# A change to a kernel

A Trainium2 kernel in raw Bass. Each change is traced through the code before it is run; then its result is given, and at the end why.

## The inputs

From the reference program:

~~~python
D_MODEL = 1024
BATCH = 1
SEQ = 512
DEPTH = 2
DEC_BATCH = 8
DEC_SEQ = 4
PAST_LEN = 2048
PAGE_SIZE = 128
F32 = jnp.float32
BRANCH_WIDTH = D_MODEL // 2
N_BRANCH = 4
A_HEAD_DIM = 64
A_HEADS = BRANCH_WIDTH // A_HEAD_DIM
A_KV_HEADS = A_HEADS // 2
IDX_HEADS = 8
IDX_DIM = 64
TOPK_MAX = 256
Q_BLOCK = 128
R_HEADS = 4
R_DK = BRANCH_WIDTH // R_HEADS
R_DV = BRANCH_WIDTH // R_HEADS
R_CHUNK = 128
ROPE_BASE = 10000.0
H_HEADS = 4
H_DK = 128
H_DV = BRANCH_WIDTH // H_HEADS
H_CHUNK = 64
MIN_FORGET = 1e-30
M_HEAD_DIM = 64
M_HEADS = BRANCH_WIDTH // M_HEAD_DIM
M_INNER = M_HEADS * M_HEAD_DIM
M_GROUPS = 2
M_STATE = 128
M_CONV = 4
M_CHUNK = 128
M_CONV_DIM = M_INNER + 2 * M_GROUPS * M_STATE
D_FF = -(-8 * D_MODEL // (3 * 256)) * 256
RMS_EPS = 1e-6
GN_EPS = 1e-6
MASK_VALUE = -1e30
SPLIT_POINTS = tuple(sum(SPLIT_SIZES[:i + 1]) for i in range(len(SPLIT_SIZES) - 1))
D_IN = sum(SPLIT_SIZES)
kernel_name = 'hybrid_dsa_retnet_hgrn2_mamba2_step'
~~~

The reference program's inputs, by name, type and shape:

~~~text
x_prompt: float32 [1, 512, 1024]
x_sample: float32 [8, 4, 1024]
cache_k: float32 [2, 160, 128, 4, 64]
cache_v: float32 [2, 160, 128, 4, 64]
cache_kidx: float32 [2, 160, 128, 64]
state_ret: float32 [2, 8, 4, 128, 128]
state_hgrn: float32 [2, 8, 4, 128, 128]
state_ssm: float32 [2, 8, 8, 64, 128]
state_conv: float32 [2, 8, 3, 1024]
page_table: int32 [8, 16]
norm1_g: float32 [2, 1024]
w_in: float32 [2, 1024, 11344]
q_norm_g: float32 [2, 64]
k_norm_g: float32 [2, 64]
lb_param: float32 [2, 512]
hgrn_norm_g: float32 [2, 128]
A_log: float32 [2, 8]
dt_bias: float32 [2, 8]
D_skip: float32 [2, 8]
conv_w: float32 [2, 4, 1024]
conv_b: float32 [2, 1024]
ssm_norm_g: float32 [2, 512]
w_branch: float32 [2, 4, 512, 1024]
w_out: float32 [2, 1024, 1024]
norm2_g: float32 [2, 1024]
w_gu: float32 [2, 1024, 5632]
w_down: float32 [2, 2816, 1024]
~~~

## The kernel

This version passes the check below. Parts that the changes do not touch are left out, as marked.

~~~python
from contextlib import ExitStack
import numpy as np
import concourse.bass as bass
from concourse import mybir
ALU = mybir.AluOpType
ACT = mybir.ActivationFunctionType
F32 = mybir.dt.float32
I32 = mybir.dt.int32
AX = mybir.AxisListType.X
P = 128
DM = 1024
SEQ = 512
# ... lines 13 to 17 left out
T = SEQ + NS
# ... lines 19 to 22 left out
KC = DM // P
# ... lines 24 to 30 left out
A_Q, A_K, A_V, A_IQ, A_IK, A_IW = 0, 512, 768, 1024, 1536, 1600
R_Q, C_Q, M_Z, M_X, M_DT, GATES = 1608, 3656, 5704, 6216, 7240, 7248
# ... lines 33 to 44 left out
def constants():
# ... lines 46 to 96 left out
    rep = np.zeros((NS, 2, 4, 8, TS))
    for b in range(NB):
        for tq in range(TS):
            rep[b * TS + tq, b // 4, b % 4, :, tq] = 1
    put("rep", rep)
    r = np.arange(P)
    wsel = np.zeros((P, 2, NB, TS))
    for g in range(2):
        wsel[r, g, 4 * g + r // 32, r % TS] = 1
    put("wsel", wsel)
    put("sum4", r[:, None] % NS == t[None])
    put("block", r[:, None] % 32)
    put("hsel", (r[:, None] // TS) % 8 == np.arange(8)[None])
# ... lines 110 to 116 stand in the diff
        sems, stage_sems, stage_stack = {}, {}, [None]
        def S(name):
            if name in LAYER_SEMS:
                if name not in sems:
                    sems[name] = es.enter_context(nc.semaphore(name))
                return sems[name]
            if name not in stage_sems:
                stage_sems[name] = stage_stack[0].enter_context(nc.semaphore(name))
            return stage_sems[name]
        def part(run, *args):
            with ExitStack() as stack:
                stage_stack[0] = stack
                run(*args)
# ... lines 130 to 139 left out
            shape = list(u.shape)
            shape[axis] = n
            return u.broadcast_to(shape)
        xT_ = sb("xT", KC * T)
        hT_ = sb("hT", KC * T)
        brT_ = sb("branchT", 16 * T)
        ring_ = sb("ring", 2 * KC * 512)
        cst = sb("cst", NCONST)
        lbt = sb("lb_both", 2 * 512)
        par = sb("layer_params", 2112)
        rows_at = es.enter_context(nc.sbuf_tensor("rows_at", [P, NB * 4], I32))
        stage = sb("stage", 4 * 512)
        arena = sb("arena", AN)
# ... lines 153 to 158 stand in the diff
        brT = brT_[:, :].rearrange("p (c t) -> p c t", c=16)
        slot = [ring_[:, i * 4096:(i + 1) * 4096] for i in range(2)]
        def K(name):
            return cst[:, C[name][0]:C[name][0] + C[name][1]]
# ... lines 163 to 168 stand in the diff
        class Arena:
            def __init__(self, t, at=0, end=None):
                self.t, self.at, self.end = t, at, end
            def take(self, *dims):
                n = int(np.prod(dims))
                a = self.t[:, self.at:self.at + n]
                self.at += n
                assert self.end is None or self.at <= self.end, self.at
                if len(dims) == 1:
                    return a
                names = "abcd"[:len(dims)]
                return a.rearrange(f"p ({' '.join(names)}) -> p {' '.join(names)}",
# ... lines 181 to 187 left out
        lb, oml = pa.take(512), pa.take(512)
        class Chain:
            def __init__(self, name):
                self.sem, self.n = S(name), 0
            def link(self, eng, ins):
                ins.then_inc(self.sem, 1)
                self.n += 1
                eng.wait_ge(self.sem, self.n)
        vch, ach = Chain("dve_step"), Chain("act_step")
        jobs = [("aq", A_Q, 512), ("akv", A_K, 512), ("iq", A_IQ, 512), ("ikiw", A_IK, 72)]
        jobs += [(f"r{i}", R_Q + 512 * i, 512) for i in range(4)]
        jobs += [(f"c{i}", C_Q + 512 * i, 512) for i in range(4)]
# ... lines 200 to 206 stand in the diff
        J = {name: i for i, (name, _, _) in enumerate(jobs)}
        issued = [0]
        def slot3(j):
            return slot[j % 2].rearrange("p (c n) -> p c n", c=KC)
        def stream(sp, upto, l):
            for j in range(issued[0], min(upto, len(jobs))):
                name, at, w = jobs[j]
                if j >= 2:
                    if jobs[j - 2][0][:2] == "dn":
                        sp.wait_ge(S("down_job_done"), j - 2 - J["dn00"] + 1)
                    else:
                        sp.wait_ge(S("proj_ready"), END[jobs[j - 2][0]])
                dst = slot3(j)
                lay = bass.ds(l, 1)
                if name[:2] == "wb":
                    src = inp["w_branch"][lay, at[0]].rearrange("o (c p) n -> p (o c) n", p=P)[:, :, at[1] * 512:at[1] * 512 + 512]
                    sp.dma_start(dst[:, 0:4, :], src).then_inc(S(f"weights_in{j % 2}"), 16)
                elif name[:2] == "wo":
                    src = inp["w_out"][lay].rearrange("o (c p) n -> p (o c) n", p=P)[:, :, at * 512:at * 512 + 512]
                    sp.dma_start(dst, src).then_inc(S(f"weights_in{j % 2}"), 16)
                elif name[:2] == "gu":
                    src = inp["w_gu"][lay].rearrange("o (c p) (u n) -> p u (o c) n", p=P, u=2)
                    for u in range(2):
                        sp.dma_start(dst[:, :, u * 256:u * 256 + 256],
                                     src[:, u, :, at * 256:at * 256 + 256]).then_inc(S(f"weights_in{j % 2}"), 16)
                elif name[:2] == "dn":
                    n = min(8, FC - 8 * at[1])
                    src = inp["w_down"][lay].rearrange("o (c p) n -> p (o c) n", p=P)[:, at[1] * 8:at[1] * 8 + n, at[0] * 512:at[0] * 512 + 512]
                    sp.dma_start(dst[:, 0:n, :], src).then_inc(S(f"weights_in{j % 2}"), 16)
                else:
                    src = inp["w_in"][lay].rearrange("o (c p) n -> p (o c) n", p=P)[:, :, at:at + w]
                    sp.dma_start(dst[:, :, 0:w], src).then_inc(S(f"weights_in{j % 2}"), 16)
            issued[0] = max(issued[0], upto)
        def arrived(pe, j):
            n = sum(32 if jobs[i][0][:2] == "gu" else 16 for i in range(j % 2, j + 1, 2))
# ... lines 242 to 244 left out
        table = []
        END = {}
        for name, _, _ in jobs:
            if name[:2] == "dn":
                continue
            if name[:2] == "gu":
                for col in (0, 256, 128, 384):
                    table += [(name, False, col, half, KC, "dve" if col >= 256 else "act") for half in range(2)]
            elif name[:2] in ("ga", "wb", "wo", "iq", "xb"):
                by = "dve" if name[:2] in ("wb", "wo") else "act"
                table += [(name, False, dc * P, half, 4 if name[:2] == "wb" else KC, by) for dc in range(4) for half in range(2)]
            else:
                table += [(name, True, tt, 0, KC, "act") for tt in range(5)]
            END[name] = len(table)
        starts = [0]
        for row in table:
            starts.append(starts[-1] + row[4])
        def in_strips(k):
            name, natural, at, _, _, _ = table[k]
            return natural and at == NT and jobs[J[name]][2] == 512
        def taken_by(k):
            return "taken_" + table[k][5], sum(1 for row in table[:k + 1] if row[5] == table[k][5])
        def product(pe, k, c):
            name, natural, at, half, kn, _ = table[k]
            j = J[name]
            if c == 0:
                if k == 0 or table[k - 1][0] != name:
                    arrived(pe, j)
                    if name == "wo0":
                        pe.wait_ge(S("merged"), 48)
                if k >= 2:
                    sem, n = taken_by(k - 2)
                    pe.wait_ge(S(sem), n)
            if k == 0:
                pe.wait_ge(S("h_ready"), c + 1)
            if name == "gu0" and table[k - 1][0] != name:
                pe.wait_ge(S("h_ready"), KC + c + 1)
            bank = ps[6 + k % 2]
            if natural:
                t0, m = tiles[at]
                w = jobs[j][2]
                if in_strips(k):
                    for x in range(4):
                        mm = pe.matmul(bank[x * NS:x * NS + NS, 0:P], hT[:, c, t0:t0 + m], slot3(j)[:, c, x * P:x * P + P],
                                       start=(c == 0), stop=(c == kn - 1))
                else:
                    mm = pe.matmul(bank[0:m, 0:w], hT[:, c, t0:t0 + m], slot3(j)[:, c, 0:w], start=(c == 0), stop=(c == kn - 1))
            else:
                if name[:2] == "wb":
                    src = brT[:, 4 * jobs[j][1][0] + c, half * HALF:half * HALF + HALF]
                elif name[:2] == "wo":
                    src = mg[:, c, half * HALF:half * HALF + HALF]
                else:
                    src = hT[:, c, half * HALF:half * HALF + HALF]
                mm = pe.matmul(bank[:, 0:HALF], slot3(j)[:, c, at:at + P], src, start=(c == 0), stop=(c == kn - 1))
# ... lines 300 to 302 left out
        def take_act(act, k):
            name, natural, at, half, _, by = table[k]
# ... lines 305 to 307 left out
            bank = ps[6 + k % 2]
            t = slice(half * HALF, half * HALF + HALF)
            if natural:
                t0, m = tiles[at]
            if name == "aq" and in_strips(k):
                for x in range(4):
                    ins = act.activation(keep_at["qn"][0:m, at, x * P:x * P + P], bank[x * NS:x * NS + NS, 0:P], ACT.Copy)
            elif name == "akv" and in_strips(k):
                for x in range(4):
                    dst = keep_at["kn" if x < 2 else "vn"][0:m, at, x % 2 * P:x % 2 * P + P]
                    ins = act.activation(dst, bank[x * NS:x * NS + NS, 0:P], ACT.Copy)
            elif name == "aq":
                ins = act.activation(keep_at["qn"][0:m, at, :], bank[0:m, :], ACT.Copy)
            elif name == "akv":
                act.activation(keep_at["kn"][0:m, at, :], bank[0:m, 0:256], ACT.Copy)
                ins = act.activation(keep_at["vn"][0:m, at, :], bank[0:m, 256:512], ACT.Copy)
            elif name == "iq":
                ins = act.activation(keep_at["iqT"][:, at // P, t], bank[:, 0:HALF], ACT.Copy)
            elif name == "ikiw":
                for u in range(2):
# ... lines 328 to 337 stand in the diff
                i, n = spills[0] % 4, spills[0] // 4
                if n:
                    act.wait_ge(S(f"spilled{i}"), 16 * n)
                st = stage[:, i * 512:i * 512 + 512]
                if name[:3] == "xbc":
                    c = 4 * int(name[3]) + at // P
                    ins = act.activation(st[:, 0:HALF], bank[:, 0:HALF], ACT.Copy)
                    dst, src = (spill_x[c * P:c * P + P, t], st[:, 0:HALF])
                elif name == "dt":
                    ins = act.activation(st[0:m, 0:8], bank[0:m, 0:8], ACT.Copy)
                    dst, src = (spill_dt[t0:t0 + m, :], st[0:m, 0:8])
                else:
                    row = 8 if name == "z" else int(name[1]) + (4 if name[0] == "c" else 0)
                    if in_strips(k):
                        ins = act.activation(st[:, 0:P], bank[:, 0:P], ACT.Copy)
                        dst, src = (spill[row, t0:t0 + m, :].rearrange("t (x n) -> x t n", x=4), st[:, 0:P])
                    else:
                        ins = act.activation(st[0:m, :], bank[0:m, :], ACT.Copy)
                        dst, src = (spill[row, t0:t0 + m, :], st[0:m, :])
                spills[0] += 1
                ins.then_inc(S("taken_act"), 1)
                act.wait_ge(S("taken_act"), taken_by(k)[1])
                act.dma_start(dst, src).then_inc(S(f"spilled{i}"), 16)
                return
            ins.then_inc(S("taken_act"), 1)
        merges = [0]
        def take_dve(dve, k):
            name, natural, at, half, _, by = table[k]
            if by != "dve":
                return
            dve.wait_ge(S("proj_ready"), k + 1)
            bank = ps[6 + k % 2]
# ... lines 370 to 389 stand in the diff
                dve.wait_ge(S("taken_act"), taken_by(gate)[1])
                n = 2 * jobs[J[name]][1] + (at - 256) // P
                dve.tensor_tensor(ff_ref[0][:, n, t], bank[:, 0:HALF], sg[:, (at - 256) // P, t], ALU.mult).then_inc(S("taken_dve"), 1)
        done = {"pe": 0, "act": 0, "dve": 0}
        ff_ref = [None]
        def fill_to(who, eng, upto):
            if who == "pe":
                for x in range(done["pe"], upto):
                    k = max(i for i in range(len(table)) if starts[i] <= x)
                    product(eng, k, x - starts[k])
                done["pe"] = max(done["pe"], upto)
                return
            k = max(i for i in range(len(table)) if starts[i] < max(upto, 1))
            take_to(who, eng, k - 1)
        def take_to(who, eng, upto):
# ... lines 405 to 411 stand in the diff
            done[who] = max(done[who], upto)
        def finish_to(who, eng, name):
            if who == "pe":
                fill_to("pe", eng, starts[END[name]])
            else:
                take_to(who, eng, END[name])
        class Share:
            def __init__(self, last, weights):
                self.a = {w: starts_at[0] for w in ("pe", "act", "dve")}
                self.a0, self.b = starts_at[0], starts[END[last]]
                self.cum = np.cumsum(weights) / np.sum(weights)
                self.p = {"pe": 0, "act": 0, "dve": 0}
                self.last = last
                starts_at[0] = self.b
            def point(self, who, eng):
                x = self.a0 + int(round((self.b - self.a0) * self.cum[self.p[who]]))
                self.p[who] += 1
                fill_to(who, eng, x)
            def end(self, who, eng):
                assert self.p[who] in (0, len(self.cum)) or who == "dve", (who, self.p[who], len(self.cum))
                finish_to(who, eng, self.last)
        starts_at = [0]
        def prologue():
            ar = Arena(arena, 0, AN)
            xnat = ar.take(5, DM)
            with nc.Block() as block:
# ... lines 438 to 449 left out
                def _(pe):
                    pe.wait_ge(S("consts_in"), 16)
                    pe.wait_ge(S("x_in"), 32)
                    for c in range(KC):
                        if c >= 2:
                            pe.wait_ge(S("x_taken"), c - 1)
                        for tt, (t0, m) in enumerate(tiles):
                            dst = ps[c % 2][:, t0:t0 + m] if m == P else ps[2 + c % 2][:, 0:m]
                            mm = pe.transpose(dst, xnat[0:m, tt, c * P:c * P + P], ident[0:m, 0:m])
                        mm.then_inc(S("x_turned"), 1)
                @block.scalar
                def _(act):
                    for c in range(KC):
                        act.wait_ge(S("x_turned"), c + 1)
                        act.activation(xT[:, c, 0:SEQ], ps[c % 2][:, :], ACT.Copy)
                        act.activation(xT[:, c, SEQ:T], ps[2 + c % 2][:, 0:NS], ACT.Copy).then_inc(S("x_taken"), 1)
# ... lines 466 to 490 left out
                sp.sem_clear(S("dve_step"))
        vch.n = 0
        rstd = brT_[:, 0:T]
        def rms_dve(dve, gain, with_params, l):
            for c in range(KC):
                dve.tensor_tensor(hT[:, c, :], xT[:, c, :], xT[:, c, :], ALU.mult).then_inc(S("sq_ready"), 1)
# ... lines 497 to 501 left out
            for c in range(KC):
                dve.scalar_tensor_tensor(hT[:, c, :], xT[:, c, :], gain[:, c:c + 1], rstd, ALU.mult, ALU.mult).then_inc(S("h_ready"), 1)
        def rms_pe(pe):
            for c in range(KC):
                pe.wait_ge(S("sq_ready"), c + 1)
                for half in range(2):
                    mm = pe.matmul(ps[half][:, 0:HALF], ones, hT[:, c, half * HALF:half * HALF + HALF], start=(c == 0), stop=(c == KC - 1))
            mm.then_inc(S("sq_summed"), 1)
        def rms_act(act):
            act.wait_ge(S("sq_summed"), 1)
            act.activation(rstd[:, 0:HALF], ps[0][:, 0:HALF], ACT.Ln, bias=eps, scale=1.0 / DM)
            ach.link(act, act.activation(rstd[:, HALF:T], ps[1][:, 0:HALF], ACT.Ln, bias=eps, scale=1.0 / DM))
            act.activation(rstd, rstd, ACT.Exp, scale=-0.5).then_inc(S("rstd_ready"), 1)
        def load_params(sp, l):
# ... lines 516 to 527 left out
            for dst, name in ((gq, "q_norm_g"), (gk, "k_norm_g"), (ghg, "hgrn_norm_g"), (dtb, "dt_bias"),
                              (alog, "A_log"), (dskip, "D_skip"), (gssm, "ssm_norm_g")):
                sp.dma_start(dst, row(name)).then_inc(S("params_in"), 16)
        def stage_a(l):
# ... lines 532 to 537 left out
            idx_at = ar.at
            ikT = ar.take(T)
            iqT = ar.take(4, T)
            keep = ar.at
            k2T = ar.take(4, T)
            kn = ar.take(5, 256)
            ikd = ar.take(5, 2, 64)
            qn = ar.take(5, 512)
            tmp = Arena(brT_, 4 * T, 16 * T).take(5, 512)
            kdup = ar.take(5, 4, 2, 64)
            ssq, ssk = ar.take(5 * 8), ar.take(5 * 4)
            with nc.Block() as block:
                @block.sync
# ... lines 551 to 556 stand in the diff
                    rms_dve(dve, g1, True, l)
                @block.gpsimd
                def _(pool):
                    for a in (qn, kn, vn, iwn):
                        ins = pool.memset(a[:, 4, :], 1.0)
                    ins = pool.memset(ikd[:, 4, :, :], 1.0)
                    ins.then_inc(S("a_padded"), 1)
                @block.tensor
                def _(pe):
                    rms_pe(pe)
                    finish_to("pe", pe, "ikiw")
                @block.scalar
                def _(act):
# ... lines 570 to 573 left out
            done["dve"] = END["ikiw"]
            starts_at[0] = starts[END["ikiw"]]
            share = Share("r0", [6, 12] + [1.2] * 10)
            with nc.Block() as block:
# ... lines 578 to 592 left out
                def _(act):
# ... lines 594 to 598 left out
                    for g in range(10):
                        act.wait_ge(S("a_turned"), g + 1)
                        if g < 9:
                            dst = qT[:, g] if g < 4 else k2T[:, g - 4] if g < 8 else ikT
                            act.activation(dst[:, 0:SEQ], ps[g % 2][:, :], ACT.Copy)
                            ins = act.activation(dst[:, SEQ:T], ps[2 + g % 2][:, 0:NS], ACT.Copy)
# ... lines 605 to 610 left out
                def _(pe):
# ... lines 612 to 614 left out
                    for g in range(10):
# ... lines 616 to 625 left out
                        for i, (t0, m) in enumerate(tiles):
# ... lines 627 to 632 left out
                            dst = ps[g % 2][:, t0:t0 + m] if m == P else ps[2 + g % 2][:, 0:m]
                            mm = pe.transpose(dst, src, ident[0:m, 0:m])
# ... lines 635 to 657 left out
            weights = []
            for i in range(NT):
                weights += [1] * 8 + [(1, 18, 25, 34)[i]] + [1] * 18
            share = Share("r3", weights)
            with nc.Block() as block:
                @block.sync
                def _(sp):
                    stream(sp, J["r3"] + 3, l)
# ... lines 666 to 800 left out
        def stage_a_sample(l, idx_at, keep, vn, kTs, iwn, qT, ikT, iqT):
# ... lines 802 to 825 left out
            def gather(pool, dst, name, b, c, sem):
                src = inp[name].rearrange("l n (k x) g d -> (l n k) (x g d)" if name != "cache_kidx" else "l n (k x) d -> (l n k) (x d)", x=4)
                at = bass.IndirectOffsetOnAxis(ap=rows_at[:, b * 4 + c:b * 4 + c + 1], axis=0)
                pool.indirect_dma_start(dst, None, src, at, bounds_check=n_rows - 1).then_inc(S(sem), 16)
# ... lines 830 to 834 left out
            share = Share("dt", [1.2] * 16 + [2.6] * 32 + [6, 8] + [4] + [1] * 16 + [3] + [1] * 16)
            with nc.Block() as block:
                @block.sync
                def _(sp):
                    stream(sp, J["dt"] + 3, l)
# ... lines 840 to 1041 left out
                def _(dve):
# ... lines 1043 to 1072 left out
                    for g in range(2):
                        for c in range(5):
# ... lines 1075 to 1077 left out
                            dst, add = St[:, g, c * 512:c * 512 + w], ps[4 + u % 2][:, 0:w]
                            if c < 4:
                                dst, add = dst.rearrange("r (x p) -> r x p", x=4), add.rearrange("r (p x) -> r x p", x=4)
                            dve.tensor_tensor(dst, dst, add, ALU.add).then_inc(S("bias_added"), 1)
# ... lines 1082 to 1093 left out
        GAMMA = [1.0 - 2.0 ** (-5 - h) for h in range(4)]
        def stage_retention(l):
            lay = bass.ds(l, 1)
            ar = Arena(arena, 0, ANB)
            inputs = ar.take(2, 4, 512)
            q, k, v, g = ((lambda i, n=n: inputs[:, i % 2, n]) for n in range(4))
            S0 = ar.take(NB, 4, P)
            Sp = ar.take(4, P)
            t1, t2 = ar.take(512), ar.take(512)
            sm = ar.take(2, 4)
            qm = ar.take(NB, NS)
            sc = Arena(brT_, 8 * T, 16 * T)
            qT, kT, A = sc.take(4 * P), sc.take(4 * P), sc.take(4 * P)
# ... lines 1107 to 1114 stand in the diff
                    def turn(i):
                        m = tiles[i][1]
                        pe.wait_ge(S("b_qk_ready"), i + 1)
                        for bank, src in ((ps[0], qr), (ps[1], kr)):
                            for h in range(4):
                                mm = pe.transpose(bank[:, h * m:h * m + m], src[0:m, h * P:h * P + P], ident[0:m, 0:m])
                        mm.then_inc(S("b_turned"), 1)
                    share.point("pe", pe)
                    turn(0)
                    for i, (t0, m) in enumerate(tiles):
                        last = i == 4
                        share.point("pe", pe)
                        pe.wait_ge(S("b_turn_taken"), i + 1)
# ... lines 1128 to 1169 left out
                def _(act):
                    def gate(i):
# ... lines 1172 to 1180 left out
                    gate(0)
                    take_turned(0)
                    for i, (t0, m) in enumerate(tiles):
                        share.point("act", act)
                        if i < 4:
                            gate(i + 1)
# ... lines 1187 to 1199 left out
                def _(dve):
                    hv = lambda a, m: a[0:m, :].rearrange("p (h d) -> p h d", h=4)
                    L = vch.link
                    def rotate(i):
# ... lines 1204 to 1209 left out
                        for src, dst in ((q, qr), (k, kr)):
                            x1, x2 = hv(src(i), m)[:, :, 0:64], hv(src(i), m)[:, :, 64:128]
                            y1, y2 = hv(dst, m)[:, :, 0:64], hv(dst, m)[:, :, 64:128]
# ... lines 1213 to 1278 left out
                def _(sp):
                    for w in range(4):
                        sp.wait_ge(S(f"spilled{w}"), 16 * 5)
                    for i, (t0, m) in enumerate(tiles):
# ... lines 1283 to 1289 left out
                        if i >= 2:
                            stream(sp, min(job0 + i - 1, job0 + 2), l)
# ... lines 1292 to 1294 left out
                    sp.dma_start(inputs[:, 1], spill[4:8, 0:P, :].rearrange("j t n -> t j n")).then_inc(S("next_tile_in"), 16)
                    sp.wait_ge(S("b_prompt_state"), 1)
                    sp.dma_start(out["ret_prompt"][lay].rearrange("o b h d e -> d (o b h) e"), Sp).then_inc(S("ret_stored"), 16)
                    stream(sp, job0 + 4, l)
                    sp.wait_ge(S("b_state_new"), 8)
                    sp.dma_start(out["ret_sample"][lay].rearrange("o b h d e -> d (o b h) e"), S0.rearrange("p b h e -> p (b h) e")).then_inc(S("ret_stored"), 16)
        def stage_hgrn(l):
# ... lines 1302 to 1309 left out
            dec = ar.take(NB, 4)
            sf = ar.take(512)
            qm = ar.take(NB, NS)
            sc = Arena(brT_, 12 * T, 16 * T)
            qT, kT0, A, kd = sc.take(4 * P), sc.take(4 * P), sc.take(4 * P), sc.take(512)
            sc = Arena(brT_, 0, 4 * T)
            E = sc.take(2, 512)
            Vx = sc.take(NB, P)
            vx = Vx.rearrange("p b e -> p (b e)")
            D, kT = vx[:, 0:512], (kT0, vx[:, 512:1024])
            F1, F2 = vx[:, 0:512], vx[:, 512:1024]
            nlv = [7, 7, 7, 7, 2]
            lv0 = [0, 7, 14, 21, 28]
# ... lines 1323 to 1330 stand in the diff
                def _(pe):
                    def z_sums(i, x):
                        m = tiles[i][1]
                        if x < nlv[i]:
                            pe.matmul(ps[zbank[x % 2]][0:m, :], K("lv_sum").rearrange("p (l t) -> p l t", l=7)[0:m, x, 0:m], sf[0:m, :]).then_inc(S("c_lv_z"), 1)
                    def start_tile(i):
                        m = tiles[i][1]
                        last = i == 4
                        triu, aft = (K("tri_s")[0:NS], K("after_s")[0:NS]) if last else (tri, after)
                        pe.wait_ge(S("c_logf"), i + 1)
                        pe.matmul(ps[3][0:m, :], triu, sf[0:m, :])
                        pe.matmul(ps[4][0:m, :], aft, sf[0:m, :])
                        for h in range(4):
# ... lines 1344 to 1422 left out
                def _(act):
                    def gates(i):
                        m = tiles[i][1]
                        if i == 0:
                            act.wait_ge(S("next_tile_in"), 16)
                        else:
                            act.wait_ge(S(f"c_tile_in{i % 2}"), 16 * ((i + 1) // 2))
                        ach.link(act, act.activation(sf[0:m, :], k(i)[0:m, :], ACT.Sigmoid))
                        act.activation(k(i)[0:m, :], k(i)[0:m, :], ACT.Sigmoid, scale=-1.0).then_inc(S("c_gates"), 1)
# ... lines 1432 to 1458 left out
                    gates(0)
# ... lines 1460 to 1462 left out
                    for i, (t0, m) in enumerate(tiles):
# ... lines 1464 to 1466 left out
                        for x in range(nlv[i] + 1):
# ... lines 1468 to 1474 left out
                            if x == nlv[i] - 1 and i < 4:
                                gates(i + 1)
# ... lines 1477 to 1493 left out
                def _(dve):
# ... lines 1495 to 1518 left out
                    for i, (t0, m) in enumerate(tiles):
# ... lines 1520 to 1534 left out
                        def level_add(x):
# ... lines 1536 to 1538 left out
                            dst = A if x == 0 else D
                            dve.tensor_tensor(dst[0:m, 0:4 * m].rearrange("p (h n) -> p h n", h=4),
# ... lines 1541 to 1580 left out
                        else:
                            forget(i + 1)
                            dve.wait_ge(S("c_out"), i + 1)
                            if i == 0:
                                dve.wait_ge(S("ret_stored"), 32)
# ... lines 1586 to 1615 left out
                def _(sp):
                    for i, (t0, m) in enumerate(tiles):
# ... lines 1618 to 1621 left out
                        if i == 1:
                            sp.wait_ge(S("ret_stored"), 32)
# ... lines 1624 to 1626 left out
                        if i >= 2:
                            stream(sp, min(job0 + i - 1, job0 + 2), l)
                    sp.wait_ge(S("c_prompt_state"), 1)
                    sp.dma_start(out["hgrn_prompt"][lay].rearrange("o b h d e -> d (o b h) e"), Sp).then_inc(S("hgrn_stored"), 16)
                    stream(sp, job0 + 4, l)
        def stage_ssm(l):
            lay = bass.ds(l, 1)
            ar = Arena(arena, 0, ANB)
            dt, a = ar.take(5, 8), ar.take(5, 8)
            xc = ar.take(8, T)
            keep = ar.at
            raw = Arena(brT_, 0, 8 * T).take(8, SEQ + 3)
            ar = Arena(arena, 2 * 4 * 512 + NB * 4 * P + 4 * P, ANB)
            raws = ar.take(8, NB, 7)
            xs_in = ar.take(8, NS)
            cv = Arena(brT_, 12 * T, 16 * T)
            cp, cs = cv.take(DM), cv.take(DM)
            cst_in = cs
            tail = ar.take(8, NB * 3)
# ... lines 1646 to 1652 stand in the diff
                    pool.memset(raw[:, :, 0:3], 0.0)
                    pool.memset(dt[:, 4, :], 0.0).then_inc(S("d_padded"), 1)
                @block.vector
                def _(dve):
                    L = vch.link
                    share.point("dve", dve)
                    dve.wait_ge(S("conv_in_taken"), 1)
                    dve.wait_ge(S("d_in"), 16 * 5)
                    L(dve, dve.tensor_copy(raws[:, :, :, 3:7], xs_in.rearrange("p c (b t) -> p c b t", b=NB)))
                    dve.tensor_copy(tail.rearrange("p c (b j) -> p c b j", b=NB), raws[:, :, :, 4:7]).then_inc(S("tail_ready"), 1)
                    L(dve, dve.tensor_tensor(ut, dt, bc(dtb, 1, 5), ALU.add))
                    L(dve, dve.tensor_scalar(au, ut, -1.0, None, ALU.mult))
                    dve.tensor_tensor(au, au, ut, ALU.max).then_inc(S("dt_abs"), 1)
# ... lines 1666 to 1683 left out
                def _(act):
# ... lines 1685 to 1693 left out
                    for c in range(8):
                        if c == 7:
                            act.wait_ge(S("hgrn_stored"), 32)
# ... lines 1697 to 1722 left out
                    mm.then_inc(S("conv_state_turned"), 1)
                @block.sync
                def _(sp):
                    for w in range(4):
                        sp.wait_ge(S(f"spilled{w}"), 16 * (17 if w < 2 else 16))
                    sp.dma_start(cst_in[0:24, :], inp["state_conv"][lay].rearrange("o b j n -> (o b j) n")).then_inc(S("conv_in"), 16)
                    sp.dma_start(xs_in, spill_x[:, SEQ:T].rearrange("(c p) t -> p c t", p=P)).then_inc(S("d_in"), 16)
                    sp.wait_ge(S("d_padded"), 1)
                    sp.dma_start(dt[:, 0:4, :], spill_dt[0:SEQ].rearrange("(t p) h -> p t h", p=P)).then_inc(S("d_in"), 16)
                    sp.dma_start(dt[0:NS, 4, :], spill_dt[SEQ:T]).then_inc(S("d_in"), 16)
                    for half in range(2):
                        sp.dma_start(raw[:, half * 4:half * 4 + 4, 3:SEQ + 3],
# ... lines 1735 to 1741 stand in the diff
            ar = Arena(arena, keep, ANB)
            z = ar.take(2, 512)
            h0 = Arena(brT_, 0, 8 * T).take(NB, 4, P)
            AW, W = ar.take(8 * P), ar.take(8 * P)
            xn2, xw, hp, y = ar.take(2, 512), ar.take(512), ar.take(512), ar.take(512)
            t_x = AW[:, 512:1024]
            Bn2 = ar.take(2, 256)
            ec2 = ar.take(2, 3, 8)
            wt = ar.take(8)
            ss = ar.take(2)
            dec = ar.take(4, NB)
            t = xw
            hs = (W[:, 0:512], AW[:, 0:512])
            CM = W[:, 512:1024].rearrange("p (g b t) -> p g b t", g=2, b=NB)
            Bx = AW.rearrange("p (b s) -> p b s", b=NB)
            def load_state(sp):
# ... lines 1758 to 1765 stand in the diff
                    for i, (t0, m) in enumerate(tiles):
                        if i >= 2:
                            sp.wait_ge(S("d_y"), i - 1)
                        sp.dma_start(z[0:m, i % 2, :], spill[8, t0:t0 + m, :]).then_inc(S(f"z_in{i % 2}"), 16)
                        if i == 1:
                            load_state(sp)
                        if i >= 2:
                            stream(sp, min(job0 + i - 1, job0 + 2), l)
                    stream(sp, job0 + 4, l)
                    sp.wait_ge(S("ssm_new"), 8)
                    sp.dma_start(out["ssm_sample"][lay].rearrange("o b (q x) p s -> (x p) (o b q) s", x=2), h0.rearrange("p b q s -> p (b q) s")).then_inc(S("ssm_stored"), 16)
                    sp.wait_ge(S("ssm_prompt_ready"), 1)
                    sp.dma_start(out["ssm_prompt"][lay].rearrange("o b (q x) p s -> (x p) (o b q) s", x=2), hp.rearrange("p (q s) -> p q s", q=4)).then_inc(S("ssm_stored"), 16)
# ... lines 1779 to 1971 left out
                        dve.tensor_reduce(ss[0:m, :], v3(t, m, 2), AX, ALU.add).then_inc(S("d_sq"), 1)
                        if not last:
                            segments(i + 1)
                        share.point("dve", dve)
                        share.point("dve", dve)
                        dve.wait_ge(S("d_rstd"), i + 1)
                        L(dve, dve.tensor_tensor(v3(y, m, 2), v3(y, m, 2), bc(ss[0:m, :], 2, 256), ALU.mult))
                        dve.tensor_tensor(y[0:m, :], y[0:m, :], gssm[0:m, :], ALU.mult).then_inc(S("d_y"), 1)
                        dve.wait_ge(S("d_y_turned"), i + 1)
                        share.point("dve", dve)
                    share.end("dve", dve)
        def stage_merge(l):
# ... lines 1984 to 1989 stand in the diff
                def _(pe):
                    finish_to("pe", pe, "wo1")
                @block.scalar
                def _(act):
                    finish_to("act", act, "wo1")
                @block.vector
                def _(dve):
                    finish_to("dve", dve, "wo1")
        def stage_ff(l):
            ar = Arena(arena, 0, AN - 4 * T)
            ff = ar.take(FC, T)
            ff_ref[0] = ff
            with nc.Block() as block:
                @block.sync
                def _(sp):
                    stream(sp, len(jobs), l)
                @block.tensor
                def _(pe):
                    rms_pe(pe)
                    finish_to("pe", pe, "gu10")
                    sem, n = taken_by(len(table) - 1)
                    pe.wait_ge(S(sem), n)
                    for db in range(2):
                        for r in range(3):
                            j = J[f"dn{db}{r}"]
                            arrived(pe, j)
                            for c in range(min(8, FC - 8 * r)):
                                fc = 8 * r + c
                                for dc in range(4):
                                    w = slot3(j)[:, c, dc * P:dc * P + P]
                                    if db and fc == 0:
                                        pe.wait_ge(S("down_taken"), dc + 1)
                                    for half in range(2):
                                        mm = pe.matmul(ps[2 * dc + half][:, 0:HALF], w, ff[:, fc, half * HALF:half * HALF + HALF],
# ... lines 2024 to 2030 left out
                def _(dve):
                    rms_dve(dve, g2, False, l)
                    finish_to("dve", dve, "gu10")
                    for db in range(2):
                        dve.wait_ge(S("down_job_done"), 3 * (db + 1))
                        for dc in range(4):
                            for half in range(2):
                                x = xT[:, db * 4 + dc, half * HALF:half * HALF + HALF]
                                ins = dve.tensor_tensor(x, x, ps[2 * dc + half][:, 0:HALF], ALU.add)
# ... lines 2040 to 2052 left out
        def epilogue():
            ar = Arena(arena, 0, AN)
            yn = ar.take(5, DM)
            with nc.Block() as block:
                @block.tensor
                def _(pe):
                    for u in range(10):
# ... lines 2060 to 2063 left out
                        for c in range(4):
                            mm = pe.transpose(ps[u % 2][0:m, c * P:c * P + P], xT[:, half * 4 + c, t0:t0 + m], ident)
# ... lines 2066 to 2080 left out
OUTS = [("y_prompt", (1, SEQ, DM)), ("y_sample", (NB, TS, DM)),
        ("k_prompt", (DEPTH, 1, SEQ, 4, 64)), ("v_prompt", (DEPTH, 1, SEQ, 4, 64)), ("kidx_prompt", (DEPTH, 1, SEQ, 64)),
        ("ret_prompt", (DEPTH, 1, 4, P, P)), ("hgrn_prompt", (DEPTH, 1, 4, P, P)), ("ssm_prompt", (DEPTH, 1, 8, 64, P)),
        ("conv_prompt", (DEPTH, 1, 3, DM)),
        ("k_sample", (DEPTH, NB, TS, 4, 64)), ("v_sample", (DEPTH, NB, TS, 4, 64)), ("kidx_sample", (DEPTH, NB, TS, 64)),
        ("ret_sample", (DEPTH, NB, 4, P, P)), ("hgrn_sample", (DEPTH, NB, 4, P, P)), ("ssm_sample", (DEPTH, NB, 8, 64, P)),
        ("conv_sample", (DEPTH, NB, 3, DM))]
def build(nc, arrays):
    inp = {n: nc.dram_tensor(f"in_{n}", a.shape, mybir.dt.from_np(a.dtype), kind="ExternalInput").ap() for n, a in arrays.items()}
    out = {n: nc.dram_tensor(f"out_{n}", s, F32, kind="ExternalOutput").ap() for n, s in OUTS}
# ... lines 2091 to 2100 left out
~~~

## The check

Each version is built for the chip and then run in the instruction-level simulator with its race detector on. The run must end, and the outputs must be finite and agree with the reference within bounds. A version can fail by a data race, a semaphore race, a deadlock, NaN or inf, wrong values, a read of memory that it has not written, or a refusal by the build. The simulator fills memory that was never written with NaN and refuses most reads of bytes that still belong to an earlier tile.

## Change 1, to the kernel above

~~~diff
--- before.py
+++ after.py
@@ -110,7 +110,7 @@
     return c.astype(np.float32)
 HALF = T // 2
 LAYER_SEMS = ("proj_ready", "taken_act", "taken_dve", "weights_in0", "weights_in1", "down_job_done", "dve_step", "act_step",
-              "merged", "spilled0", "spilled1", "spilled2", "spilled3", "h_ready", "next_tile_in", "ret_stored", "hgrn_stored", "ssm_stored")
+              "merged", "spilled0", "spilled1", "spilled2", "spilled3", "h_ready", "next_tile_in", "ret_stored", "hgrn_stored", "ssm_stored", "x_saved", "x_back")
 def trunk(nc, inp, out):
     es = ExitStack()
     with es:
@@ -153,6 +153,7 @@
         spill = nc.dram_tensor("spill", [9, T, 512], F32).ap()
         spill_x = nc.dram_tensor("spill_x", [DM, T], F32).ap()
         spill_dt = nc.dram_tensor("spill_dt", [T, 8], F32).ap()
+        saved_x = nc.dram_tensor("saved_x", [DM // 2, T], F32).ap().rearrange("(c p) t -> p c t", p=P)
         ps = [es.enter_context(nc.psum_tensor(f"ps{i}", [P, 512], F32)) for i in range(8)]
         xT = xT_[:, :].rearrange("p (c t) -> p c t", c=KC)
         hT = hT_[:, :].rearrange("p (c t) -> p c t", c=KC)
@@ -163,6 +164,7 @@
         ident, ones, tri, after = K("ident"), K("ones"), K("tri"), K("after")
         eps = K("eps")
         sg = arena[:, AN - 4 * T:AN].rearrange("p (c t) -> p c t", c=4)
+        gates = (sg, xT[:, 4:8, :])
         merge_tmp = arena[:, AN - 5 * T:AN - 4 * T].rearrange("p (i t) -> p i t", i=2)
         mg = arena[:, AN - 13 * T:AN - 5 * T].rearrange("p (c t) -> p c t", c=8)
         ANB = AN - 13 * T
@@ -200,7 +202,12 @@
         jobs += [("z", M_Z, 512), ("xbc0", M_X, 512), ("xbc1", M_X + 512, 512), ("dt", M_DT, 8)]
         for n in range(4):
             for db in range(2):
-                jobs += [(f"gate{n}{db}", GATES + n * DM + db * 512, 512), (f"wb{n}{db}", (n, db), 512)]
+                if n == 0 and db == 0:
+                    jobs += [("gate00", GATES, 512)]
+                n2, d2 = n + db, 1 - db
+                if n2 < 4:
+                    jobs += [(f"gate{n2}{d2}", GATES + n2 * DM + d2 * 512, 512)]
+                jobs += [(f"wb{n}{db}", (n, db), 512)]
         jobs += [(f"wo{db}", db, 512) for db in range(2)]
         jobs += [(f"gu{i}", i, 512) for i in range(11)]
         jobs += [(f"dn{db}{r}", (db, r), 512) for db in range(2) for r in range(3)]
@@ -328,10 +335,13 @@
                     act.activation(keep_at["ikd"][0:m, at, u, :], bank[0:m, 0:64], ACT.Copy)
                 ins = act.activation(keep_at["iwn"][0:m, at, :], bank[0:m, 64:72], ACT.Copy, scale=8 ** -0.5)
             elif name[:4] == "gate":
-                ins = act.activation(sg[:, at // P, t], bank[:, 0:HALF], ACT.Copy)
+                dst = gates[int(name[5])]
+                if name == "gate01" and at == 0 and half == 0:
+                    act.wait_ge(S("x_saved"), 16)
+                ins = act.activation(dst[:, at // P, t], bank[:, 0:HALF], ACT.Copy)
                 if at == 3 * P and half == 1:
                     ach.link(act, ins)
-                    ins = act.activation(sg[:, :, :], sg[:, :, :], ACT.Sigmoid)
+                    ins = act.activation(dst, dst, ACT.Sigmoid)
             elif name[:2] == "gu":
                 ins = act.activation(sg[:, at // P, t], bank[:, 0:HALF], ACT.Silu)
             else:
@@ -370,20 +380,22 @@
             t = slice(half * HALF, half * HALF + HALF)
             if name[:2] == "wb":
                 n, db = jobs[J[name]][1]
-                gate = max(i for i in range(k) if table[i][0][:4] == "gate")
-                dve.wait_ge(S("taken_act"), taken_by(gate)[1])
+                dve.wait_ge(S("taken_act"), taken_by(END[f"gate{n}{db}"] - 1)[1])
+                gate = gates[db][:, at // P, t]
                 dst = mg[:, db * 4 + at // P, t]
                 if n == 0:
-                    dve.tensor_tensor(dst, bank[:, 0:HALF], sg[:, at // P, t], ALU.mult).then_inc(S("taken_dve"), 1)
+                    dve.tensor_tensor(dst, bank[:, 0:HALF], gate, ALU.mult).then_inc(S("taken_dve"), 1)
                 else:
                     tm = merge_tmp[:, k % 2, :]
-                    dve.tensor_tensor(tm, bank[:, 0:HALF], sg[:, at // P, t], ALU.mult).then_inc(S("taken_dve"), 1)
+                    dve.tensor_tensor(tm, bank[:, 0:HALF], gate, ALU.mult).then_inc(S("taken_dve"), 1)
                     dve.wait_ge(S("taken_dve"), taken_by(k)[1])
                     dve.tensor_tensor(dst, dst, tm, ALU.add).then_inc(S("merged"), 1)
                     merges[0] += 1
                     dve.wait_ge(S("merged"), merges[0])
             elif name[:2] == "wo":
                 dst = xT[:, jobs[J[name]][1] * 4 + at // P, t]
+                if name == "wo1" and at == 0 and half == 0:
+                    dve.wait_ge(S("x_back"), 16)
                 dve.tensor_tensor(dst, dst, bank[:, 0:HALF], ALU.add).then_inc(S("taken_dve"), 1)
             else:
                 gate = k - 2
@@ -405,7 +417,8 @@
             for k in range(done[who], upto):
                 if who == "act" and (table[k][0][:4] == "gate" or table[k][0][:2] == "gu") and table[k][5] == "act":
                     last = [i for i in range(k) if table[i][5] == "dve" and
-                            (table[k][0][:4] == "gate" or table[i][0][:2] == "wo" or table[i][2] - 256 == table[k][2])]
+                            (table[k][0][:4] == "gate" and table[i][0][3:] == table[k][0][5:] or
+                             table[k][0][:2] == "gu" and (table[i][0][:2] == "wo" or table[i][2] - 256 == table[k][2]))]
                     if last:
                         eng.wait_ge(S("taken_dve"), taken_by(last[-1])[1])
                 (take_act if who == "act" else take_dve)(eng, k)
@@ -551,6 +564,7 @@
                 def _(sp):
                     stream(sp, 1, l)
                     load_params(sp, l)
+                    sp.dma_start(saved_x, xT[:, 4:8, :]).then_inc(S("x_saved"), 16)
                     stream(sp, J["ikiw"] + 3, l)
                 @block.vector
                 def _(dve):
@@ -1107,8 +1121,8 @@
             kd = (sc.take(512), ar.take(512))
             qr, kr = sc.take(512), sc.take(512)
             Vx = sc.take(NB, P)
-            share = Share("wb01", [6] + [1] * 25)
-            job0 = J["gate01"]
+            share = Share("wb00", [6] + [1] * 25)
+            job0 = J["wb00"] - 1
             with nc.Block() as block:
                 @block.tensor
                 def _(pe):
@@ -1323,8 +1337,8 @@
             weights = [4]
             for i in range(5):
                 weights += [1] * (2 * nlv[i] + 1) + [4, 5, 2, 6, 4]
-            share = Share("wb11", weights)
-            job0 = J["gate11"]
+            share = Share("wb10", weights)
+            job0 = J["wb10"] - 1
             zbank = (0, 5)
             with nc.Block() as block:
                 @block.tensor
@@ -1646,7 +1660,7 @@
             acc, accs = ar.take(2, SEQ), cv.take(2, NS)
             ut, au = ar.take(5, 8), ar.take(5, 8)
             ea = ar.take(8)
-            share = Share("wb20", [4] + [1] * 8)
+            share = Share("wb11", [4] + [1] * 8)
             with nc.Block() as block:
                 @block.gpsimd
                 def _(pool):
@@ -1735,7 +1749,7 @@
                                      spill_x[half * 512:half * 512 + 512, 0:SEQ].rearrange("(c p) t -> p c t", p=P)).then_inc(S("d_in"), 16)
                     S0 = arena[:, 2 * 4 * 512:2 * 4 * 512 + NB * 4 * P].rearrange("p (b h e) -> p (b h) e", b=NB, h=4)
                     sp.dma_start(out["hgrn_sample"][lay].rearrange("o b h d e -> d (o b h) e"), S0).then_inc(S("hgrn_stored"), 16)
-                    stream(sp, J["wb21"] + 1, l)
+                    stream(sp, J["wb20"] + 1, l)
                     sp.wait_ge(S("conv_state_ready"), 1)
                     sp.dma_start(out["conv_prompt"][lay].rearrange("o b j n -> (o b j) n"), cp[0:3, :]).then_inc(S("conv_stored"), 16)
                     sp.dma_start(out["conv_sample"][lay].rearrange("o b j n -> (o b j) n"), cs[0:24, :]).then_inc(S("conv_stored"), 16)
@@ -1758,8 +1772,8 @@
                 for b in range(0, NB, 2):
                     sp.dma_start(h0[:, b:b + 2].rearrange("p b q s -> p (b q) s"),
                                  inp["state_ssm"][lay, b:b + 2].rearrange("o b (q x) p s -> (x p) (o b q) s", x=2)).then_inc(S("ssm_in"), 16)
-            share = Share("wb21", [1, 4] + [2, 2, 2, 2, 1] * 5)
-            job0 = J["gate21"]
+            share = Share("wb20", [1, 4] + [2, 2, 2, 2, 1] * 5)
+            job0 = J["wb20"] - 1
             with nc.Block() as block:
                 @block.sync
                 def _(sp):
@@ -1984,6 +1998,9 @@
             with nc.Block() as block:
                 @block.sync
                 def _(sp):
+                    stream(sp, J["wo0"] + 1, l)
+                    sp.wait_ge(S("taken_dve"), taken_by(END["wb31"] - 1)[1])
+                    sp.dma_start(xT[:, 4:8, :], saved_x).then_inc(S("x_back"), 16)
                     stream(sp, J["wo1"] + 3, l)
                     sp.wait_ge(S("ssm_stored"), 32)
                 @block.tensor
~~~

### Trace

1. Hunks in order.
 - `LAYER_SEMS` gains `x_saved` and `x_back`.
 - A DRAM tensor `saved_x` of 512 rows by T is added.
 - `gates = (sg, xT[:, 4:8, :])` gives the db=1 gate a home in the upper half of xT.
 - The job list is reordered so that each gate comes one product earlier.
 - `take_act` writes `gates[int(name[5])]`; gate01 first waits for `x_saved`.
 - `take_dve` looks the gate up by name; wo1 first waits for `x_back`.
 - `take_to` makes a gate wait only for the last wb row of the same db.
 - `stage_a` stores xT[:, 4:8].
 - The share ends change: retention wb01→wb00, hgrn wb11→wb10, first ssm share wb20→wb11, second ssm share wb21→wb20. The `job0` values and one stream bound follow.
 - `stage_merge` reloads xT[:, 4:8] on SP.

2. The job order, by hand. n=0, db=0 appends gate00, then gate01 (n2=0, d2=1), then wb00. n=0, db=1 appends gate10 and wb01. n=1 gives gate11, wb10, then gate20, wb11. n=2 gives gate21, wb20, gate30, wb21. n=3 gives gate31, wb30, then wb31 alone, because n2=4 fails `n2 < 4`. From gate00 at J0: gate01 +1, wb00 +2, gate10 +3, wb01 +4, gate11 +5, wb10 +6, gate20 +7, wb11 +8, gate21 +9, wb20 +10, gate30 +11, wb21 +12, gate31 +13, wb30 +14, wb31 +15, wo0 +16. All sixteen names occur once.

3. Can the weight ring deadlock? Slot j waits for `END[jobs[j - 2][0]]`. Retention: `job0` = J0+1, and `stream(sp, job0 + 4, l)` ends at J0+4, which needs J0+2 = wb00, the share's last job. Hgrn: `job0` = J0+5, the stream ends at J0+8 and needs wb10, again the last. The first ssm block streams wb20 at J0+10 and needs wb11, its last. The second: `job0` = J0+9, ends at J0+12, needs wb20. Merge: wo0 needs wb30, then wo1 needs wb31. Every stream's last load waits for a job that ends within its block, so a cycle is unlikely here.

4. Does a gate overwrite one still in use? The condition `table[i][0][3:] == table[k][0][5:]` compares "wb00"[3:] = "0" with "gate10"[5:] = "0". gate10 waits for wb00's eighth row, and gate11 for wb01's. gate00 and gate01 have no earlier wb row. "gu10"[3:] is also "0", but those rows lie after every gate and `range(k)` excludes them. DVE waits on `taken_by(END[f"gate{n}{db}"] - 1)`, the increment carried by the Sigmoid because `ins` is reassigned to it. The gate handoff is sound.

5. Is xT[:, 4:8] safe? The store is issued in stage_a's first block; the printed rms reads are in that stage. gate01 runs in retention behind `act.wait_ge(S("x_saved"), 16)`, and 16 is the full count of one DMA. The reload is issued after `taken_dve` reaches wb31's last row, the last reader of gates[1]. wo1's addition waits for `x_back` 16, while wo0 touches only chunks 0 to 3. The last gate writer, gate31, comes before its own wb31 multiply. The clearing of layer semaphores between layers is left out; both names join the list. The operands remain SBUF, or one PSUM input on DVE, which is legal. This part closes.

6. The moved reads remain. A wb product reads `brT[:, 4 * jobs[j][1][0] + c, ...]`. For wb01, n=0, so PE reads chunks 0 to 3, brT_ columns 0 to 4T = 2176. Formerly wb01 ended the retention share. Now retention ends at wb00, and the hgrn share runs gate10, wb01, gate11, wb10. Who else uses columns 0 to 2176 during hgrn?

7. The hgrn stage does: `sc = Arena(brT_, 0, 4 * T)`, `E = sc.take(2, 512)`, `Vx = sc.take(NB, P)`. E is columns 0 to 1023, and Vx is 1024 to 2047. `D, kT = vx[:, 0:512], ...` places D at 1024 to 1535, and F1, F2 alias the same Vx. Chunk 1 of branch 0 is 544 to 1087 and chunk 2 is 1088 to 1631, so D lies over both. `level_add` prints `dst = A if x == 0 else D` followed by `dve.tensor_tensor(dst[0:m, ...`. That is a real DVE write into the bytes wb01 has yet to read.

8. When do these meet? The share holds 64+32+64+32 = 192 products. The weights sum to 4 + 4·36 + 26 = 174, about 1.10 products per unit. wb01 is products 64 to 95, roughly units 58 to 87. Tile 0 occupies units 4 to 40, tile 1 units 40 to 76, tile 2 starts at 76 with fifteen unit points for its levels. wb01 is thus read in tile 1's tail and among tile 2's levels. By then tile 0 has already run its level additions through D, so the branch data is gone from those columns on every schedule.

9. Is the meeting merely wrong data, or also unordered? `product` waits on `arrived` and on `taken_by(k - 2)`; neither names a semaphore of the level work. The latter follows the consumer of projection banks, not each D write. While PE runs fill products between levels of tile 2, DVE rewrites D for a level already given to it, and its inputs come from PE work issued earlier. PE instructions are in order among themselves, but that does not order a DVE write against a later PE read. The skill's architecture page says the engines run in parallel and synchronize only through semaphores. The PE level waits are among the left-out lines and could order some pairs. The printed fill has no wait for all of them, and DVE writes that lie directly beside the fill points are the likely unordered pair.

10. Does the same happen to branch 1? wb11 reads brT_ 4T to 8T, columns 2176 to 4351. It now sits in the first ssm share, where `raw = Arena(brT_, 0, 8 * T).take(8, SEQ + 3)` covers columns 0 to 4119. The pool memset there has no printed wait in front, and SP loads raw by DMA after the spill waits. Some left-out convolution waits may order PE behind those DMAs, but the branch bytes are overwritten anyway. wb20 reads 8T to 12T, outside both raw and h0. wb21 and the n=3 products run in merge, with no printed scratch over their branches.

11. Weighing. Gates, ring, save and reload trace cleanly. The moved shares leave wb01 reading branch 0 while hgrn uses that region as scratch, and wb11 reading branch 1 under raw. The values must be wrong if the run reaches comparison. The unordered PE read against the DVE write to D (and uses of E and Vx) would be met earlier, during simulation of the hgrn block. The forecast is a data race, with wrong values as the alternative if the hidden waits order every pair.

Verdict before the run: it fails with a data race (chance of passing: 3 in 100).

### Result

The version failed with a data race.

~~~text
RaceCondition: Single-core race (core 0)
READ(branchT) without proper synchronization with prior op WRITE(branchT) which is DVE instruction #684, but this READ is only synchronized with DVE instructions through #681.
Prior Instruction I-7694 : DVE TensorScalarPtr wait:S[dve_step]>=323 out=[dt.float32@branchT_set+1024:[[8704, 128], [1, 512]]] in=[dt.float32@arena_set+9772:[[17840, 128], [1, 512]], 0.0000000000000000008673617379884035] op0=AluOpType.max reverse0=False op1=AluOpType.bypass reverse1=False apply_transpose=False is_tensor_scalar_addr=False is_scalar_tensor_tensor=False is_tensor_tensor_scan=False negate_second_output=False 
Current Instruction I-6634 :  PE Matmult out=[dt.float32@ps7_set:[[512, 128], [1, 272]]] in=[dt.float32@branchT_set+1088:[[8704, 128], [1, 272]], dt.float32@ring_set+1024:[[8192, 128], [1, 128]]] start_tensor_calc=False stop_tensor_calc=False tile_size=(128, 128) tile_position=(0, 0) 
~~~

## Trying a fix

Steps 6 to 10 found it: `wb01` reads `branchT` 1088 to 1359, inside DVE #684's write of 1024 to 1535, synchronized only through #681. A repair must finish `wb01` in retention and `wb11` in hgrn, keeping the gate order; share ends, `job0` and stream bound move together.

~~~diff
--- before.py
+++ after.py
@@ -1122,6 +1122,6 @@
             qr, kr = sc.take(512), sc.take(512)
             Vx = sc.take(NB, P)
-            share = Share("wb00", [6] + [1] * 25)
-            job0 = J["wb00"] - 1
+            share = Share("wb01", [6] + [1] * 25)
+            job0 = J["wb01"] - 1
             with nc.Block() as block:
                 @block.tensor
@@ -1338,6 +1338,6 @@
             for i in range(5):
                 weights += [1] * (2 * nlv[i] + 1) + [4, 5, 2, 6, 4]
-            share = Share("wb10", weights)
-            job0 = J["wb10"] - 1
+            share = Share("wb11", weights)
+            job0 = J["wb11"] - 1
             zbank = (0, 5)
             with nc.Block() as block:
@@ -1661,5 +1661,5 @@
             ut, au = ar.take(5, 8), ar.take(5, 8)
             ea = ar.take(8)
-            share = Share("wb11", [4] + [1] * 8)
+            share = Share("wb20", [4] + [1] * 8)
             with nc.Block() as block:
                 @block.gpsimd
@@ -1750,5 +1750,5 @@
                     S0 = arena[:, 2 * 4 * 512:2 * 4 * 512 + NB * 4 * P].rearrange("p (b h e) -> p (b h) e", b=NB, h=4)
                     sp.dma_start(out["hgrn_sample"][lay].rearrange("o b h d e -> d (o b h) e"), S0).then_inc(S("hgrn_stored"), 16)
-                    stream(sp, J["wb20"] + 1, l)
+                    stream(sp, J["wb21"] + 1, l)
                     sp.wait_ge(S("conv_state_ready"), 1)
                     sp.dma_start(out["conv_prompt"][lay].rearrange("o b j n -> (o b j) n"), cp[0:3, :]).then_inc(S("conv_stored"), 16)
@@ -1773,6 +1773,6 @@
                     sp.dma_start(h0[:, b:b + 2].rearrange("p b q s -> p (b q) s"),
                                  inp["state_ssm"][lay, b:b + 2].rearrange("o b (q x) p s -> (x p) (o b q) s", x=2)).then_inc(S("ssm_in"), 16)
-            share = Share("wb20", [1, 4] + [2, 2, 2, 2, 1] * 5)
-            job0 = J["wb20"] - 1
+            share = Share("wb21", [1, 4] + [2, 2, 2, 2, 1] * 5)
+            job0 = J["wb21"] - 1
             with nc.Block() as block:
                 @block.sync
~~~

Branches 0 and 1 are again read out before hgrn and ssm scratch covers them. Hgrn keeps 192 products in its earlier gate, wb, gate, wb pattern. Retention grows to 256, and its SP stream at tile 2 waits for `gate01`, product 128, near the end of tile 1; a deadlock there is the main new risk. Each last stream still waits only for its share's last job. A fault in the reload of xT, never reached before, could also show. Chance of passing: 80 in 100.

The patched version passed the check.

The run confirms that the patch cures the fault on the check's terms; it was not run on a chip. The gate order, save and reload stay, with no wait added; retention now carries 256 products. No run tested the ssm hunks alone. The forecast's "waits only for its share's last job" is false: in retention the first of the two loads waits for `gate10`. Its deadlock estimate guessed at left-out fill points. Its "A repair must finish `wb01` in retention" is too strict: hgrn scratch placed off the columns of branch 0 would also remove the reported overlap (not run).

## Why change 1 failed

Accesses by two engines to the same bytes, one of them a write, need an order made by semaphores; the overview page supplies that rule, and the message and the code supply the overlap. Before the change, `Share("wb01", ...)` finished wb01 in retention, whose brT_ scratch starts at 8T. The fault would matter on a chip: the overview page of the Trainium skill calls unsynced concurrent access a real hazard, and scratch overwrites branch 0 before its read (not run).

The trace in hindsight. Steps 6 and 7 decided it. Step 9 gives the wrong pair, "DVE rewrites D for a level already given to it": the reported write is a TensorScalarPtr `max` from arena, not the printed `tensor_tensor` level addition. Its "between levels of tile 2" also misses: the read at c=2 of wb01's first row is product 66 of 192, about unit 60 of 174, in tile 1's tail (units 55 to 76), as step 8 allows. Step 9 leaned on left-out PE waits, a doubt the result settles for this pair. Step 10's wb11 under `raw`, columns 2176 to 4119, was not reached (not run); the patched version lacks it, because hgrn now ends at wb11. The job order of step 2 and the gate handoff of step 4 hold and are kept; the patched version moves step 3's share ends, `job0` values and one stream bound. Step 5's "the printed rms reads are in that stage" leaves out `rms_dve(dve, g2, False, l)` in `stage_ff`, which runs after the merge has restored xT, so its conclusion stands.

To carry over. When filler products move to another stage of a raw kernel, compare the columns they read with every scratch arena that the new stage lays over that buffer, and look for a wait that holds each overlapping scratch write until the old data has been read. A wait that holds the read until after the scratch write orders the pair but leaves wrong values.
